# A change to a kernel

A Trainium2 kernel in raw Bass. Each change is traced through the code before it is run; then its result is given, and at the end why.

## The inputs

From the reference program:

~~~python
D_MODEL = 1024
BATCH = 1
SEQ = 2048
DEPTH = 1
MIX_WIDTH = D_MODEL
ATT_WIDTH = MIX_WIDTH // 2
CONV_WIDTH = MIX_WIDTH - ATT_WIDTH
ATT_HEADS = 4
ATT_DH = ATT_WIDTH // (2 * ATT_HEADS)
ATT_VH = 2 * ATT_DH
CONV_GROUPS = 8
CONV_K = 3
D_FF = ((8 * D_MODEL // 3 + 255) // 256) * 256
N_BUCKETS = 32
MAX_DISTANCE = 128
Q_BLOCK = 128
EPS = 1e-6
IN_WIDTH = 3 * ATT_WIDTH + 3 * CONV_WIDTH
kernel_name = 'hybrid_diffattn_shortconv_encoder'
_drawn_inputs = setup_inputs
def setup_inputs(seed: int = 0) -> dict:
    key = jax.random.key(seed)
    ks = jax.random.split(key, 20)
    f32 = jnp.float32
    nrm = lambda k, shape, scale: jax.random.normal(k, shape, f32) * scale
    return {
        'x': jax.random.normal(ks[0], (BATCH, SEQ, D_MODEL), f32),
        'norm_mix_g': 1.0 + nrm(ks[1], (DEPTH, D_MODEL), 0.02),
        'w_in': nrm(ks[2], (DEPTH, D_MODEL, IN_WIDTH), D_MODEL ** -0.5),
        'lambda_q1': nrm(ks[3], (DEPTH, ATT_DH), 0.1),
        'lambda_k1': nrm(ks[4], (DEPTH, ATT_DH), 0.1),
        'lambda_q2': nrm(ks[5], (DEPTH, ATT_DH), 0.1),
        'lambda_k2': nrm(ks[6], (DEPTH, ATT_DH), 0.1),
        'subln_g': 1.0 + nrm(ks[7], (DEPTH, ATT_VH), 0.02),
        'rel_bias': nrm(ks[8], (N_BUCKETS, ATT_HEADS), 0.5),
        'conv_w': nrm(ks[9], (DEPTH, CONV_K, CONV_WIDTH), CONV_K ** -0.5),
        'w_out': nrm(ks[10], (DEPTH, MIX_WIDTH, D_MODEL), MIX_WIDTH ** -0.5),
        'norm_ffn_g': 1.0 + nrm(ks[11], (DEPTH, D_MODEL), 0.02),
        'w_gate': nrm(ks[12], (DEPTH, D_MODEL, D_FF), D_MODEL ** -0.5),
        'w_up': nrm(ks[13], (DEPTH, D_MODEL, D_FF), D_MODEL ** -0.5),
        'w_down': nrm(ks[14], (DEPTH, D_FF, D_MODEL), D_FF ** -0.5),
        'final_g': 1.0 + nrm(ks[15], (D_MODEL,), 0.02),
    }
def setup_inputs(seed=0):
    import zlib
    import numpy as np
    out = dict(_drawn_inputs(seed))
    spreads = {}
    factors = {'lambda_q1': 4.691,
     'lambda_k1': 3.414,
     'lambda_q2': 8.0,
     'subln_g': 5.848,
     'norm_ffn_g': 4.87,
     'final_g': 2.859}
    for name, (base, spread) in spreads.items():
        noise = np.random.default_rng([zlib.crc32(name.encode()), seed]).standard_normal(out[name].shape)
        drawn = base * np.exp(spread * noise) if base else spread * noise
        out[name] = __import__('jax').numpy.asarray(drawn.astype(out[name].dtype))
    for name, factor in factors.items():
        out[name] = (out[name] * factor).astype(out[name].dtype)
    return out
~~~

## The kernel

This version passes the check below. Parts that the changes do not touch are left out, as marked.

~~~python
from contextlib import ExitStack
import concourse.bass as bass
from concourse import mybir
from concourse.alu_op_type import AluOpType as ALU
FP32 = mybir.dt.float32
F32R = mybir.dt.float32r
ACT = mybir.ActivationFunctionType
AXIS = mybir.AxisListType
P = 128
BANK = 512
SEQ, D = 2048, 1024
HEADS, DH = 4, 64
D_FF = 2816
EPS = 1e-6
LAM_INIT = 0.2
# ... lines 16 to 21 stand in the diff
F_CHUNKS = D_FF // P
TILES = SEQ // 2 // P
HALF = SEQ // 2
NEAR = 3 * P
LOWEST = -3.0e38
REACH = 256
def build(nc, x, norm_mix_g, w_in, lambda_q1, lambda_k1, lambda_q2, lambda_k2, subln_g, rel_bias, conv_w,
# ... lines 29 to 34 stand in the diff
    w_in_v = w_in[0].rearrange("(kt p) n -> p kt n", p=P)
    x_rows = x[0]
    with ExitStack() as kept:
        def sem(name):
            return kept.enter_context(nc.semaphore(name))
        def keep(name, shape, dt=FP32):
            return kept.enter_context(nc.sbuf_tensor(name, shape, dt))
        identity = keep("identity", [P, P])
        neg_half = keep("neg_half", [P, 4])
        bias_edges = keep("bias_edges", [P, HEADS, 2])
        neg_lambda = keep("neg_lambda", [P, 1])
# ... lines 46 to 71 stand in the diff
        rel_loaded, gain_loaded, const_loaded = map(sem, ("rel_loaded", "gain_loaded", "const_loaded"))
        identity_ready, rel_ready, bias_mm, bias_out, bias_stored = map(
            sem, ("identity_ready", "rel_ready", "bias_mm", "bias_out", "bias_stored"))
        lam_summed, lam_exped, lam_step = map(sem, ("lam_summed", "lam_exped", "lam_step"))
        w_loaded = [sem(f"w_loaded_{i}") for i in range(3)]
        x_loaded = [sem(f"x_loaded_{i}") for i in range(2)]
        w_hi_ready = sem("w_hi_ready")
        w_lo_ready = sem("w_lo_ready")
        sumsq_ready, mean_ready, rstd_ready = map(sem, ("sumsq_ready", "mean_ready", "rstd_ready"))
        u_ready = sem("u_ready")
        turned = sem("turned")
# ... lines 83 to 132 stand in the diff
        neg_max_ready, exp_ready, recip_ready, ratio_ready, scaled, mixed_ready = map(
            sem, ("neg_max_ready", "exp_ready", "recip_ready", "ratio_ready", "scaled", "mixed_ready"))
# ... lines 135 to 138 left out
        def exists(h, t, ahead=0):
            return not isinstance(h, int) or 0 <= 16 * h + t + ahead < 16 * HEADS
# ... lines 141 to 151 left out
        def turned_bank(h, t, index):
            return tile_turned[:, (groups_before(0, 16 * h + t if isinstance(h, int) else t) + index) % 2]
        def window_slice(t, half):
# ... lines 155 to 172 stand in the diff
        def back_buf(name, shape, dt=FP32, stack=back):
            return stack.enter_context(nc.sbuf_tensor(name, shape, dt))
        z_lo = ExitStack()
        z_t_lo = back_buf("z_t_lo", [P, KT, HALF], F32R, z_lo)
# ... lines 177 to 179 left out
        rows = back_buf("rows", [P, TILES, D])
# ... lines 181 to 224 left out
        block = kept.enter_context(nc.Block())
        @block.sync
        def _(sp):
            def load_weights(triple, r, column):
                sp.wait_ge(w_lo_ready, 3 * triple + r + 1)
                sp.dma_start(w_raw[:, r], w_in_v[:, :, bass.ds(column, P)]).then_inc(w_loaded[r], 16)
            def load_x(sb, j):
                sp.wait_ge(u_ready, 4 * sb + j + 1)
                rows = x_rows[sb * BANK + j * P:sb * BANK + (j + 1) * P, :] if isinstance(sb, int) else x_rows[bass.ds(sb * BANK + j * P, P), :]
# ... lines 234 to 244 left out
            for i, vec in enumerate((lambda_q1, lambda_k1, lambda_q2, lambda_k2)):
                sp.dma_start(lam_in[:, i], vec[0:1, :].to_broadcast([P, DH])).then_inc(const_loaded, 16)
            with nc.allow_non_contiguous_dma(reason="a few hundred elements, once"):
                sp.dma_start(subln_col[:, :], subln_g.rearrange("a p -> p a")).then_inc(const_loaded, 16)
                for g in range(CONV_GROUPS):
# ... lines 250 to 257 stand in the diff
                if not first:
                    store_first(sb - 1, 2)
# ... lines 260 to 264 left out
            store_first(SB - 2, 2)
            for r in range(3):
                load_weights(1, r, 3 * P + P * r)
# ... lines 268 to 284 stand in the diff
                    sp.dma_start(conv_dram[bass.ds(P * g, P), sb * BANK:(sb + 1) * BANK],
                                 conv_y[:, sb * BANK:(sb + 1) * BANK]).then_inc(conv_stored, 16)
            with sp.Fori(0, CONV_GROUPS - 1) as g:
                for r in range(3):
                    load_weights(g + QKV_TRIPLES + 1, r, P * g + CONV_FIRST[r] + P)
# ... lines 290 to 326 stand in the diff
                    load_v(head, tt)
                if t in (8, 9) and exists(h, 16):
                    sp.wait_ge(group_turned, groups_before(h, t - 2))
                    load_v(h + 1, t - 8)
                if t == 10 and exists(h, 16):
                    sp.wait_ge(window_ready, 3 * h + 2)
                    load_near(h + 1)
                if t % 4 == 3 and exists(h, t, -11):
                    sp.wait_ge(att_ready, 4 * h + t // 4 - 2 + 1)
# ... lines 336 to 345 stand in the diff
                for t in LATER:
                    attention_step(h, t)
            for t in LATER:
                attention_step(HEADS - 1, t)
            sp.wait_ge(att_stored, 16 + 16 * 16)
            def load_rows(half, i):
                sp.wait_ge(out_stored[i], 16 * half + 16)
                sp.dma_start(rows[:, i], x_rows[bass.ds(half * HALF + i * P, P), :]).then_inc(rows_loaded[i], 16)
# ... lines 354 to 394 left out
        def _(pool):
# ... lines 396 to 398 left out
            nc.gpsimd.affine_select(out=identity[:, :], in_=identity[:, :], compare_op=ALU.not_equal, fill=1.0,
                                    base=0, pattern=[[-1, P]], channel_multiplier=1).then_inc(identity_ready, 1)
# ... lines 401 to 424 left out
            with pool.Fori(0, 2) as half:
                for n in range(2):
                    for i in range(TILES):
                        pool.wait_ge(row_mean_ready, 2 * TILES * half + TILES * n + i + 1)
# ... lines 429 to 443 stand in the diff
                if isinstance(sb, int):
                    at = slice(sb * BANK + j * P, sb * BANK + (j + 1) * P)
                else:
                    nc.scalar.activation(carrier[:, j % 2:j % 2 + 1], identity[:, 0:1], ACT.Copy)
                    at = bass.ds(sb * BANK + j * P, P)
                nc.scalar.activation(u_t[0][:, :, at], u_turned[:, j % 2], ACT.Copy).then_inc(u_hi_ready, 1)
# ... lines 450 to 457 stand in the diff
                bias_vec = stage[:, h * BANK:(h + 1) * BANK]
                act.wait_ge(bias_mm, h + 1)
                nc.scalar.activation(bias_vec, projected[:, h * BANK:(h + 1) * BANK], ACT.Copy).then_inc(bias_out, 1)
                nc.scalar.activation(bias_edges[:, h], projected[:, h * BANK:(h + 1) * BANK:2 * REACH - 1],
                                     ACT.Copy).then_inc(bias_out, 1)
                act.wait_ge(bias_out, 2 * h + 1)
                act.dma_start(bias_dram[h], bias_vec).then_inc(bias_stored, 16)
# ... lines 465 to 487 left out
            with act.Fori(1, SB - 1) as sb:
                turn_next_block(sb, False)
            evacuate_first(SB - 2, 2)
# ... lines 491 to 505 stand in the diff
                    act.wait_ge(piece_ready, 12 * g + 12 * QKV_TRIPLES + 4 * r + 4)
                    split_weights(g + QKV_TRIPLES + 1, r)
            def fill_near(h):
                act.wait_ge(near_loaded, 16 * h + 16)
                nc.scalar.activation(window[:, HALF:HALF + NEAR], near_stage[:, :], ACT.Copy).then_inc(window_ready, 1)
            def fill_far(h, side):
# ... lines 512 to 528 stand in the diff
                nc.scalar.activation(rows, rows, ACT.Exp, bias=neg_max[:, t % 2, part:part + 1],
                                     accum_out=exp_sum[:, part, t % 16:t % 16 + 1]).then_inc(exp_ready, 1)
            def split_group(h, t, index):
                tile, q = step_groups(h, t)[index]
                act.wait_ge(group_turned, groups_before(h, t) + index + 1)
                if tile is None:
                    dst = v_part[0][:, 4 * q:4 * q + 4]
                else:
                    dst = a_t[0][:, 4 * q:4 * q + 4, tile % 4 * P:(tile % 4 + 1) * P]
                nc.scalar.activation(dst, turned_bank(h, t, index), ACT.Copy).then_inc(group_hi, 1)
            def attention_step(h, t):
# ... lines 540 to 547 left out
                for what in ACT_ORDER[t % 4].split():
# ... lines 549 to 552 left out
                    if what[0] == "g" and int(what[1]) < groups:
                        split_group(h, t, int(what[1]))
                    if what == "o" and exists(h, t, -8):
                        act.wait_ge(o_ready, 4 * h + t // 4 - 1)
                        if not exists(h, t):
# ... lines 558 to 580 stand in the diff
            fill_far(0, 0)
            for t in PROLOGUE:
# ... lines 583 to 632 left out
            with act.Fori(0, 2) as half:
# ... lines 634 to 658 left out
                store_out(half, TILES - 3)
                store_out(half, TILES - 2)
# ... lines 661 to 666 stand in the diff
            dve.sem_inc(conv_evacuated, 4)
            dve.sem_inc(conv_stored, 16)
            dve.wait_ge(rel_loaded, 32)
            nc.vector.tensor_copy(rel_wide[:, :, :], rel_sb[:, :].rearrange("p (h o) -> p h o", o=1)
# ... lines 671 to 678 stand in the diff
                                        ALU.mult, ALU.add).then_inc(mean_ready, 1)
            def scale_x(sb, j):
                dve.wait_ge(rstd_ready, 4 * sb + j + 1)
                if not isinstance(sb, int) or j >= 2:
                    dve.wait_ge(turned, 4 * sb + j + 1)
                nc.vector.scalar_tensor_tensor(u_tile[:, j % 2], x_tile[:, j % 2], rstd[:, j:j + 1],
                                               mix_gain[:, :], ALU.mult, ALU.mult).then_inc(u_ready, 1)
            def split_u(sb, j):
                dve.wait_ge(u_hi_ready, 4 * sb + j + 1)
# ... lines 688 to 708 stand in the diff
            dve.wait_ge(const_loaded, 16 * N_CONST)
            nc.vector.tensor_scalar(subln_col[:, :], subln_col[:, :], 1.0 - LAM_INIT, None, ALU.mult)
            for i in range(2):
                nc.vector.tensor_tensor_reduce(out=lam_in[:, 2 * i], in0=lam_in[:, 2 * i], in1=lam_in[:, 2 * i + 1],
                                               op0=ALU.mult, op1=ALU.add, scale=1.0, scalar=0.0,
                                               accum_out=lam_sum[:, i:i + 1]).then_inc(lam_summed, 1)
            dve.wait_ge(lam_exped, 1)
# ... lines 716 to 727 stand in the diff
                    if r == 2:
                        dve.wait_ge(conv_evacuated, 4 + 12 * g + 8)
                        dve.wait_ge(conv_stored, 16 + 64 * g)
                        nc.vector.tensor_scalar(conv_y[:, :], stage[:, :], taps_of(g, 1), None, ALU.mult).then_inc(conv_step, 1)
                        dve.wait_ge(conv_step, 3 * g + 1)
                        nc.vector.scalar_tensor_tensor(conv_y[:, 1:SEQ], stage[:, 0:SEQ - 1], taps_of(g, 0),
                                                       conv_y[:, 1:SEQ], ALU.mult, ALU.add).then_inc(conv_step, 1)
# ... lines 735 to 738 left out
                    for sb in range(SB):
                        piece = slice(sb * BANK, (sb + 1) * BANK)
# ... lines 741 to 743 left out
                        elif r == 1:
                            dve.wait_ge(conv_evacuated, 4 + 12 * g + sb + 1)
                            nc.vector.tensor_tensor(stage[:, piece], projected[:, piece], stage[:, piece],
                                                    ALU.mult).then_inc(conv_evacuated, 1)
                        else:
                            nc.vector.tensor_tensor(conv_y[:, piece], projected[:, piece], conv_y[:, piece],
                                                    ALU.mult).then_inc(conv_evacuated, 1)
                    if not last:
                        split_weights(g + QKV_TRIPLES + 1, r)
            def taps_of(g, k):
# ... lines 754 to 783 stand in the diff
                                               in1=window[:, window_slice(t, half)], op0=ALU.add, op1=ALU.max,
                                               scale=1.0, scalar=LOWEST, accum_out=row_max[:, part, half:half + 1]).then_inc(bias_added, 1)
            def maximum(h, t, part):
                dve.wait_ge(bias_added, 2 + 64 * h + 4 * t + 2 * part + 2)
                nc.vector.reduce_max(neg_max[:, t % 2, part:part + 1], row_max[:, part], AXIS.X, negate=True).then_inc(neg_max_ready, 1)
            def split_group(h, t, index):
                tile, q = step_groups(h, t)[index]
                if tile is None:
                    at, parts = (slice(None), slice(4 * q, 4 * q + 4)), v_part
                else:
                    at, parts = (slice(None), slice(4 * q, 4 * q + 4), slice(tile % 4 * P, (tile % 4 + 1) * P)), a_t
                dve.wait_ge(group_hi, groups_before(h, t) + index + 1)
                nc.vector.tensor_tensor(parts[1][at], turned_bank(h, t, index), parts[0][at].bitcast(FP32), ALU.subtract).then_inc(group_lo, 1)
            def attention_step(h, t):
# ... lines 798 to 804 left out
                for what in DVE_ORDER[t % 4].split():
# ... lines 806 to 811 left out
                    if what == "r" and exists(h, t, -1):
                        tb, slot = (t - 1) % 16, (t - 1) % 2
# ... lines 814 to 816 left out
                        nc.vector.scalar_tensor_tensor(ratio[:, slot:slot + 1], exp_sum[:, 0, tb:tb + 1], neg_lambda[:, :],
                                                       recip_1[:, slot:slot + 1], ALU.mult, ALU.mult).then_inc(ratio_ready, 1)
                    if what == "h" and exists(h, t, -9):
                        back = (t // 4 - 2) % 4
                        dve.wait_ge(o_mean_ready, 4 * h + t // 4 - 1)
                        nc.vector.scalar_tensor_tensor(head_mean[:, :], sum_0_sq[:, 4 * back:4 * back + 4], EPS, o_norm[:, 0:4],
                                                       ALU.mult, ALU.add).then_inc(head_mean_ready, 1)
                    if what == "a" and exists(h, t, -11):
                        dve.wait_ge(spread_ready, 4 * h + t // 4 - 1)
# ... lines 826 to 843 stand in the diff
            with dve.Fori(0, HEADS - 1) as h:
                for t in LATER:
# ... lines 846 to 848 left out
            dve.sem_inc(m_lo_ready, 4)
            dve.sem_inc(y_added, 2)
# ... lines 851 to 866 left out
            def norm_rows(half, n, i):
                dve.wait_ge(row_rstd_ready, 2 * TILES * half + TILES * n + i + 1)
                gain, dst, done = ((ffn_gain, z_tile[:, i % 2], z_ready), (out_gain, rows[:, i], out_ready))[n]
# ... lines 870 to 944 left out
        def _(pe):
# ... lines 946 to 1008 left out
            def turn_group(h, t, index):
# ... lines 1010 to 1015 left out
                for i in range(4):
                    if tile is None:
                        src = v_stage[:, q % 2, i * P:(i + 1) * P]
                    else:
                        src = exp_0[:, tile % 4, (4 * q + i) * P:(4 * q + i + 1) * P]
# ... lines 1021 to 1027 left out
                if e == 7:
                    last.then_inc(o_ready, 1)
            def units(h, t, ahead, n):
# ... lines 1031 to 1039 stand in the diff
                for what in PE_ORDER[t % 4].split():
                    n = int(what[1:] or 0)
                    if what[0] in "sS":
# ... lines 1043 to 1056 left out
                    if what == "R" and exists(h, t, -10):
                        pe.wait_ge(head_rstd_ready, 4 * h + t // 4 - 1)
                        for j in range(4):
                            last = nc.tensor.matmul(o_norm[:, j * P:(j + 1) * P], head_rstd[:, j:j + 1].to_broadcast([P, P]), identity[:, :],
                                                    start=True, stop=True)
                        last.then_inc(spread_ready, 1)
                for index in range(PE_ORDER[t % 4].count("g"), groups):
                    turn_group(h, t, index)
            pe.wait_ge(w_lo_ready, 3 + 24)
            for what in PE_ORDER[3].split():
                if what[0] == "S":
                    units(0, 0, 0, int(what[1:]))
            for t in PROLOGUE:
                attention_step(0, t)
            with pe.Fori(0, HEADS - 1) as h:
                for t in LATER:
                    attention_step(h, t)
            for t in LATER:
                attention_step(HEADS - 1, t)
            pe.sem_inc(y_ready, 2)
# ... lines 1077 to 1163 left out
~~~

## The check

Each version is built for the chip and then run in the instruction-level simulator with its race detector on. The run must end, and the outputs must be finite and agree with the reference within bounds. A version can fail by a data race, a semaphore race, a deadlock, NaN or inf, wrong values, a read of memory that it has not written, or a refusal by the build. The simulator fills memory that was never written with NaN and refuses most reads of bytes that still belong to an earlier tile.

## Change 1, to the kernel above

~~~diff
--- before.py
+++ after.py
@@ -16,6 +16,7 @@
 KT = D // P
 SB = SEQ // BANK
 QKV_TRIPLES = 4
+QK_TILES = 8
 CONV_GROUPS = SEQ // 4 // P
 CONV_FIRST = (2048, 2560, 1536)
 KEY_TILES = SEQ // P
@@ -29,6 +30,7 @@
           w_out, norm_ffn_g, w_gate, w_up, w_down, final_g, bucket_onehot, out):
     projected_dram = nc.dram_tensor("projected_t", (16, P, SEQ), FP32, kind="Internal").ap()
     qkv_dram = projected_dram[4:16]
+    qk_lo_dram = nc.dram_tensor("projected_qk_lo_t", (QK_TILES, P, SEQ), FP32, kind="Internal").ap()
     conv_dram = projected_dram[0:4].rearrange("g p s -> (g p) s")
     att_dram = nc.dram_tensor("att_t", (D // 2, SEQ), FP32, kind="Internal").ap()
     bias_dram = nc.dram_tensor("bias_vectors", (HEADS, P, 2 * REACH), FP32, kind="Internal").ap()
@@ -46,26 +48,28 @@
         subln_col = keep("subln_col", [P, 1])
         carrier = keep("carrier", [P, 4])
         front = ExitStack()
-        def buf(name, shape, dt=FP32):
-            return front.enter_context(nc.sbuf_tensor(name, shape, dt))
-        x_tile = buf("x_tile", [P, 2, D])
-        u_tile = buf("u_tile", [P, 2, D])
-        mix_gain = buf("mix_gain", [P, D])
-        u_t = [buf(f"u_t_{n}", [P, KT, SEQ], F32R) for n in ("hi", "lo")]
-        w_raw = buf("w_raw", [P, 3, KT, P])
-        w_part = [buf(f"w_part_{n}", [P, 3, KT, P], F32R) for n in ("hi", "lo")]
-        stage = buf("stage", [P, SEQ])
-        conv_y = buf("conv_y", [P, SEQ])
-        taps = buf("taps", [P, CONV_GROUPS, 3])
-        sumsq = buf("sumsq", [P, 4])
-        mean_eps = buf("mean_eps", [P, 4])
-        rstd = buf("rstd", [P, 4])
-        onehot = buf("onehot", [32, 2 * REACH])
-        rel_sb = buf("rel_sb", [32, HEADS])
-        rel_wide = buf("rel_wide", [32, HEADS, P])
-        lam_in = buf("lam_in", [P, 4, DH])
-        lam_sum = buf("lam_sum", [P, 2])
-        lam_exp = buf("lam_exp", [P, 2])
+        base = (nc.sbuf_base + 63) // 64 * 64
+        def placed(offset, name, shape, dt=FP32):
+            return nc.alloc_sbuf_tensor_at(name, shape, dt, offset=base + offset)
+        x_tile = placed(0, "x_tile", [P, 2, D])
+        u_tile = placed(8192, "u_tile", [P, 2, D])
+        mix_gain = placed(16384, "mix_gain", [P, D])
+        u_t = [placed(20480 + 65536 * n, f"u_t_{'hi' if n == 0 else 'lo'}", [P, KT, SEQ], F32R) for n in range(2)]
+        w_raw = placed(151552, "w_raw", [P, 3, KT, P])
+        w_part = [placed(163840 + 12288 * n, f"w_part_{'hi' if n == 0 else 'lo'}", [P, 3, KT, P], F32R) for n in range(2)]
+        stage = placed(188416, "stage", [P, SEQ])
+        conv_y = placed(196608, "conv_y", [P, SEQ])
+        onehot = placed(204800, "onehot", [32, 2 * REACH])
+        rel_wide = placed(206848, "rel_wide", [32, HEADS, P])
+        lam_in = placed(208896, "lam_in", [P, 4, DH])
+        taps = placed(209920, "taps", [P, CONV_GROUPS, 3])
+        sumsq = placed(209984, "sumsq", [P, 4])
+        mean_eps = placed(210016, "mean_eps", [P, 4])
+        rstd = placed(210048, "rstd", [P, 4])
+        rel_sb = placed(210080, "rel_sb", [32, HEADS])
+        lam_sum = placed(210112, "lam_sum", [P, 2])
+        lam_exp = placed(210144, "lam_exp", [P, 2])
+        first_lo = [stage[:, 3 * BANK:], conv_y[:, 2 * BANK:3 * BANK], conv_y[:, 3 * BANK:]]
         projected = front.enter_context(nc.psum_tensor("projected", [P, 4 * BANK], FP32))
         u_turned = front.enter_context(nc.psum_tensor("u_turned", [P, 2, KT, P], FP32))
         front.close()
@@ -83,50 +87,45 @@
         u_hi_ready = sem("u_hi_ready")
         u_lo_ready = sem("u_lo_ready")
         piece_ready = sem("piece_ready")
+        piece_hi_ready = sem("piece_hi_ready")
         piece_staged = sem("piece_staged")
         stored = [sem(f"stored_{i}") for i in range(4)]
+        lo_stored = [sem(f"lo_stored_{i}") for i in range(4)]
         conv_evacuated = sem("conv_evacuated")
         conv_step = sem("conv_step")
         conv_stored = sem("conv_stored")
         N_CONST = 4 + 1 + CONV_GROUPS
         mid = ExitStack()
-        def mid_buf(name, shape, dt=FP32):
-            return mid.enter_context(nc.sbuf_tensor(name, shape, dt))
-        exp_1 = mid_buf("exp_1", [P, 2, SEQ])
-        q_stage = mid_buf("q_stage", [P, 2, BANK])
-        a_t = [mid_buf(f"a_t_{n}", [P, KEY_TILES, BANK], F32R) for n in ("hi", "lo")]
-        k_sum = mid_buf("k_sum", [P, 2, 2, SEQ], F32R)
-        q_part = [mid_buf(f"q_part_{n}", [P, 2, 2, BANK], F32R) for n in ("hi", "lo")]
-        v_part = [mid_buf(f"v_part_{n}", [P, KEY_TILES, P], F32R) for n in ("hi", "lo")]
-        exp_0 = mid_buf("exp_0", [P, 4, SEQ])
-        window = mid_buf("window", [P, 2 * HALF + NEAR])
-        k_stage = mid_buf("k_stage", [P, 2, BANK])
-        v_stage = mid_buf("v_stage", [P, 2, BANK])
-        near_stage = mid_buf("near_stage", [P, NEAR])
-        o_t = mid_buf("o_t", [P, BANK])
-        o_sq = mid_buf("o_sq", [P, BANK])
-        att_out = mid_buf("att_out", [P, BANK])
-        mean_col = mid_buf("mean_col", [P, 1])
-        row_max = mid_buf("row_max", [P, 2, 2])
-        neg_max = mid_buf("neg_max", [P, 2, 2])
-        exp_sum = mid_buf("exp_sum", [P, 2, 16])
-        sum_0_sq = mid_buf("sum_0_sq", [P, 16])
-        recip_1 = mid_buf("recip_1", [P, 2])
-        ratio = mid_buf("ratio", [P, 2])
-        head_mean = mid_buf("head_mean", [P, 4])
-        head_rstd = mid_buf("head_rstd", [P, 4])
-        wait_pad = mid_buf("wait_pad", [P, 4])
+        k_sum = placed(0, "k_sum", [P, 2, 2, SEQ], F32R)
+        a_t = [placed(32768 + 32768 * n, f"a_t_{'hi' if n == 0 else 'lo'}", [P, KEY_TILES, BANK], F32R) for n in range(2)]
+        exp_0 = placed(98304, "exp_0", [P, 4, SEQ])
+        v_part = [placed(131072 + 8192 * n, f"v_part_{'hi' if n == 0 else 'lo'}", [P, KEY_TILES, P], F32R) for n in range(2)]
+        o_t = placed(147456, "o_t", [P, BANK])
+        o_sq = placed(149504, "o_sq", [P, BANK])
+        q_part = [placed(159744 - 8192 * n, f"q_part_{'hi' if n == 0 else 'lo'}", [P, 2, 2, BANK], F32R) for n in range(2)]
+        window = placed(167936, "window", [P, 2 * HALF + NEAR])
+        exp_1 = placed(177664, "exp_1", [P, 2, SEQ])
+        att_out = placed(194048, "att_out", [P, BANK])
+        v_stage = placed(202240, "v_stage", [P, 2, BANK])
+        near_stage = placed(206336, "near_stage", [P, NEAR])
+        mean_col = placed(210176, "mean_col", [P, 1])
+        row_max = placed(210208, "row_max", [P, 2, 2])
+        neg_max = placed(210240, "neg_max", [P, 2, 2])
+        exp_sum = placed(210272, "exp_sum", [P, 2, 16])
+        sum_0_sq = placed(210400, "sum_0_sq", [P, 16])
+        recip_1 = placed(210464, "recip_1", [P, 2])
+        ratio = placed(210496, "ratio", [P, 2])
+        head_mean = placed(210528, "head_mean", [P, 4])
+        head_rstd = placed(210560, "head_rstd", [P, 4])
+        wait_pad = placed(210592, "wait_pad", [P, 4])
         scores = mid.enter_context(nc.psum_tensor("scores", [P, 2, HALF], FP32))
         tile_turned = mid.enter_context(nc.psum_tensor("tile_turned", [P, 2, 4, P], FP32))
         o_sum = mid.enter_context(nc.psum_tensor("o_sum", [P, BANK], FP32))
         o_norm = mid.enter_context(nc.psum_tensor("o_norm", [P, BANK], FP32))
         mid.close()
-        q_loaded, k_loaded, near_loaded, att_stored = map(sem, ("q_loaded", "k_loaded", "near_loaded", "att_stored"))
-        first_k_loaded = sem("first_k_loaded")
+        k_loaded, near_loaded, att_stored = map(sem, ("k_loaded", "near_loaded", "att_stored"))
+        q_loaded = [sem(f"q_loaded_{i}") for i in range(2)]
         v_loaded = [sem(f"v_loaded_{i}") for i in range(2)]
-        q_hi_ready, k_hi_ready = sem("q_hi_ready"), sem("k_hi_ready")
-        q_ready = sem("q_ready")
-        k_ready = sem("k_ready")
         window_ready = sem("window_ready")
         scores_ready = sem("scores_ready")
         bias_added = sem("bias_added")
@@ -155,18 +154,20 @@
             start = HALF * half + 15 * P - P * (t % 16) - (14 * P - HALF)
             start = min(max(start, 0), HALF + NEAR)
             return slice(start, start + HALF)
+        def weight_scale(triple, r):
+            return DH ** -0.5 if isinstance(triple, int) and 3 * triple + r < HEADS else 1.0
         PROLOGUE, LATER = range(0, 8), range(8, 24)
-        K_LOAD_STEPS, K_SPLIT_STEPS = (8, 9, 11, 12), (9, 11, 12, 14)
+        K_LOAD_STEPS = (8, 9, 11, 12)
         PE_ORDER = ("s1 g0 g1 s2 s3 g2 g3 M",
                     "s0 s1 g0 g1 s2 g2 e0 s3 e1 g3 e2",
                     "s0 e3 g0 s1 g1 e4 s2 s3 e5 g2 R",
                     "s0 e6 g0 s1 g1 s2 g2 e7 s3 g3 g4 S0")
         ACT_ORDER = ("x1 g0 o g1 x0 g2 g3",
-                     "x1 g0 q g1 g2 x0 g3",
+                     "x1 g0 g1 g2 x0 g3",
                      "x1 g0 g1 x0 g2",
                      "x1 g0 g1 g2 x0 g3 g4")
         DVE_ORDER = ("b0 r b1 m0 g0 g1 b2 b3 g2 m1 g3",
-                     "b0 r g0 h b1 g1 m0 b2 g2 b3 q m1 g3",
+                     "b0 r g0 h b1 g1 m0 b2 g2 b3 m1 g3",
                      "b0 r b1 m0 g0 b2 g1 b3 m1 g2",
                      "a b0 r g0 b1 m0 g1 g2 b2 b3 m1 g3 g4")
         back = ExitStack()
@@ -250,8 +251,9 @@
                     sp.dma_start(taps[:, g], conv_w[0, :, g * P:(g + 1) * P].rearrange("k p -> p k")).then_inc(const_loaded, 16)
             def store_first(sb, r):
                 sp.wait_ge(piece_staged, 3 + 3 * sb + r + 1)
-                dst = qkv_dram[r, :, sb * BANK:(sb + 1) * BANK] if isinstance(sb, int) else qkv_dram[r, :, bass.ds(sb * BANK, BANK)]
-                sp.dma_start(dst, stage[:, r * BANK:(r + 1) * BANK]).then_inc(stored[r], 16)
+                rows = slice(sb * BANK, (sb + 1) * BANK) if isinstance(sb, int) else bass.ds(sb * BANK, BANK)
+                sp.dma_start(qkv_dram[r, :, rows], stage[:, r * BANK:(r + 1) * BANK]).then_inc(stored[r], 16)
+                sp.dma_start(qk_lo_dram[r, :, rows], first_lo[r]).then_inc(lo_stored[r], 16)
             def next_block(sb, first):
                 for j in range(4):
                     load_x(sb + 1, j)
@@ -268,17 +270,17 @@
             for r in range(3):
                 store_first(SB - 1, r)
             def store_qkv(t, r):
+                tile = 3 * t + r
                 for sb in range(SB):
+                    piece = slice(sb * BANK, (sb + 1) * BANK)
                     sp.wait_ge(piece_staged, 3 + 12 * t + 4 * r + sb + 1)
-                    sp.dma_start(qkv_dram[bass.ds(3 * t + r, 1), :, sb * BANK:(sb + 1) * BANK],
-                                 stage[:, sb * BANK:(sb + 1) * BANK]).then_inc(stored[sb], 16)
-            with sp.Fori(1, QKV_TRIPLES - 1) as t:
+                    sp.dma_start(qkv_dram[tile, :, piece], stage[:, piece]).then_inc(stored[sb], 16)
+                    if tile < QK_TILES:
+                        sp.dma_start(qk_lo_dram[tile, :, piece], conv_y[:, piece]).then_inc(lo_stored[sb], 16)
+            for t in range(1, QKV_TRIPLES):
                 for r in range(3):
-                    load_weights(t + 1, r, 3 * P * t + 3 * P + P * r)
+                    load_weights(t + 1, r, 3 * P * t + 3 * P + P * r if t + 1 < QKV_TRIPLES else CONV_FIRST[r])
                     store_qkv(t, r)
-            for r in range(3):
-                load_weights(QKV_TRIPLES, r, CONV_FIRST[r])
-                store_qkv(QKV_TRIPLES - 1, r)
             def store_conv(g):
                 for sb in range(SB):
                     sp.wait_ge(conv_evacuated, 4 + 12 * g + 8 + sb + 1)
@@ -290,37 +292,43 @@
                 store_conv(g)
             for sb in range(SB):
                 sp.wait_ge(stored[sb], 16 + 16 * ((4 if sb < 3 else 0) + 9))
-            for half in range(2):
-                sp.dma_start(q_stage[half * DH:(half + 1) * DH], qkv_dram[0, :, 0:BANK].rearrange("(c r) s -> r c s", c=2)
-                             ).then_inc(q_loaded, 16)
-                sp.dma_start(exp_1[half * DH:(half + 1) * DH], qkv_dram[HEADS].rearrange("(c r) s -> r c s", c=2)
-                             ).then_inc(first_k_loaded, 16)
-            store_conv(CONV_GROUPS - 1)
-            sp.wait_ge(conv_stored, 16 + 64 * CONV_GROUPS)
-            sp.wait_ge(bias_stored, 16 * HEADS)
-            sp.wait_ge(piece_ready, 12 * QKV_TRIPLES + 12 * CONV_GROUPS)
-            sp.wait_ge(u_lo_ready, 2 + 4 * SB)
-            def load_q(h, b):
-                sp.wait_ge(q_ready, 4 * h + b + 1)
-                for half in range(2):
-                    src = qkv_dram[bass.ds(h + b // 4, 1), :, (b % 4) * BANK:(b % 4 + 1) * BANK]
-                    sp.dma_start(q_stage[half * DH:(half + 1) * DH], src.rearrange("o (c r) s -> r (o c) s", c=2)).then_inc(q_loaded, 16)
+                sp.wait_ge(lo_stored[sb], 16 + 16 * ((4 if sb < 3 else 0) + 5))
+            def load_q(block):
+                h, b = block
+                for n, src in enumerate((qkv_dram, qk_lo_dram)):
+                    piece = src[bass.ds(h + b // 4, 1), :, (b % 4) * BANK:(b % 4 + 1) * BANK].rearrange("o (c r) s -> r (o c) s", c=2)
+                    for half in range(2):
+                        sp.dma_start(q_part[n][half * DH:(half + 1) * DH, b % 2].bitcast(FP32), piece).then_inc(q_loaded[b % 2], 16)
             def load_k(h, j):
-                sp.wait_ge(k_ready, 4 * h + j + 1)
-                for half in range(2):
-                    src = qkv_dram[bass.ds(h + HEADS, 1), :, j * BANK:(j + 1) * BANK]
-                    sp.dma_start(k_stage[half * DH:(half + 1) * DH], src.rearrange("o (c r) s -> r (o c) s", c=2)).then_inc(k_loaded, 16)
+                for n, src in enumerate((qkv_dram[HEADS:2 * HEADS], qk_lo_dram[HEADS:2 * HEADS])):
+                    piece = src[bass.ds(h, 1), :, j * BANK:(j + 1) * BANK].rearrange("o (c r) s -> r (o c) s", c=2)
+                    slot = k_sum[n * DH:(n + 1) * DH, bass.ds(h % 2, 1), :, j * BANK:(j + 1) * BANK]
+                    sp.dma_start(slot.rearrange("p o c s -> p (o c) s").bitcast(FP32), piece).then_inc(k_loaded, 16)
             def load_v(h, j):
                 sp.dma_start(v_stage[:, j % 2], qkv_dram[bass.ds(h + 2 * HEADS, 1), :, j * BANK:(j + 1) * BANK]).then_inc(v_loaded[j % 2], 16)
             def load_near(h):
                 row = bias_dram[bass.ds(h, 1), 0, 0:1]
                 sp.dma_start(near_stage[:, :], bass.AP(row.tensor, row.offset + P, [[2 * REACH - 1, P], [1, NEAR]])).then_inc(near_loaded, 16)
+            sp.wait_ge(u_lo_ready, 2 + 4 * SB)
+            sp.wait_ge(turned, 2 + 4 * SB)
+            for j in range(4):
+                load_k(0, j)
+            sp.wait_ge(w_lo_ready, 3 + 24)
+            load_q((0, 0))
+            store_conv(CONV_GROUPS - 1)
+            sp.wait_ge(bias_stored, 16 * HEADS)
+            load_near(0)
+            sp.wait_ge(piece_ready, 12 * QKV_TRIPLES + 12 * CONV_GROUPS)
+            load_q((0, 1))
+            sp.wait_ge(conv_stored, 16 + 64 * CONV_GROUPS)
+            load_v(0, 0)
+            load_v(0, 1)
             def attention_step(h, t):
                 tt = t % 16
                 head = h + t // 16
-                if t % 4 == 3 and exists(h, t, 5):
-                    load_q(h, t // 4 + 2)
                 if t in K_LOAD_STEPS and exists(h, 16):
+                    if t == K_LOAD_STEPS[0]:
+                        sp.wait_ge(scores_ready, 64 * h + 4 * t)
                     load_k(h + 1, K_LOAD_STEPS.index(t))
                 if tt in (2, 3) and exists(h, t):
                     sp.wait_ge(group_turned, groups_before(h, t + 1))
@@ -336,10 +344,9 @@
                     back = t // 4 - 2
                     sp.dma_start(att_dram[bass.ds(P * h + P * (back // 4), P), (back % 4) * BANK:(back % 4 + 1) * BANK],
                                  att_out[:, :]).then_inc(att_stored, 16)
-            load_near(0)
-            load_v(0, 0)
-            load_v(0, 1)
-            load_q(0, 1)
+                if t % 4 == 3 and exists(h, t, 5):
+                    sp.wait_ge(scores_ready, 64 * h + 4 * t + 4)
+                    load_q((h, t // 4 + 2))
             for t in PROLOGUE:
                 attention_step(0, t)
             with sp.Fori(0, HEADS - 1) as h:
@@ -429,15 +436,16 @@
                         nc.gpsimd.tensor_tensor(row_rstd[:, i:i + 1], row_mean[:, i:i + 1], neg_half[:, 0:1], ALU.pow).then_inc(row_rstd_ready, 1)
         @block.scalar
         def _(act):
-            act.sem_inc(piece_staged, 3)
             for i in range(4):
                 act.sem_inc(stored[i], 16)
             def split_weights(triple, r):
                 act.wait_ge(w_loaded[r], 16 * triple + 16)
-                nc.scalar.activation(w_part[0][:, r], w_raw[:, r], ACT.Copy).then_inc(w_hi_ready, 1)
+                nc.scalar.activation(w_part[0][:, r], w_raw[:, r], ACT.Copy, scale=weight_scale(triple, r)).then_inc(w_hi_ready, 1)
             def square(sb, j):
                 act.wait_ge(x_loaded[j % 2], 32 * sb + 16 * (j // 2) + 16)
-                nc.scalar.activation(conv_y[:, (j % 2) * D:(j % 2 + 1) * D], x_tile[:, j % 2], ACT.Square,
+                if not isinstance(sb, int) or sb or j:
+                    act.wait_ge(sumsq_ready, 4 * sb + j)
+                nc.scalar.activation(conv_y[:, 0:D], x_tile[:, j % 2], ACT.Square,
                                      accum_out=sumsq[:, j:j + 1]).then_inc(sumsq_ready, 1)
             def split_u(sb, j):
                 act.wait_ge(turned, 2 + 4 * sb + j + 1)
@@ -450,8 +458,8 @@
             def evacuate_first(sb, r):
                 act.wait_ge(piece_ready, 3 * sb + r + 1)
                 act.wait_ge(stored[r], 16 * sb + 16)
-                nc.scalar.activation(stage[:, r * BANK:(r + 1) * BANK], projected[:, r * BANK:(r + 1) * BANK],
-                                     ACT.Copy).then_inc(piece_staged, 1)
+                nc.scalar.activation(stage[:, r * BANK:(r + 1) * BANK].bitcast(F32R), projected[:, r * BANK:(r + 1) * BANK],
+                                     ACT.Copy).then_inc(piece_hi_ready, 1)
             square(0, 0)
             square(0, 1)
             for h in range(HEADS):
@@ -491,15 +499,20 @@
             for r in range(3):
                 evacuate_first(SB - 1, r)
                 split_weights(1, r)
-            def evacuate(t, r):
+            def split_piece(t, r):
                 for sb in range(SB):
                     act.wait_ge(piece_ready, 12 * t + 4 * r + sb + 1)
                     act.wait_ge(stored[sb], 16 + 16 * ((4 if sb < 3 else 0) - 3) + 48 * t + 16 * r)
-                    nc.scalar.activation(stage[:, sb * BANK:(sb + 1) * BANK], projected[:, sb * BANK:(sb + 1) * BANK],
-                                         ACT.Copy).then_inc(piece_staged, 1)
-            with act.Fori(1, QKV_TRIPLES) as t:
+                    if (t, r, sb) == (1, 0, 3):
+                        act.wait_ge(lo_stored[0], 16 + 64)
+                    nc.scalar.activation(stage[:, sb * BANK:(sb + 1) * BANK].bitcast(F32R), projected[:, sb * BANK:(sb + 1) * BANK],
+                                         ACT.Copy).then_inc(piece_hi_ready, 1)
+            for t in range(1, QKV_TRIPLES):
                 for r in range(3):
-                    evacuate(t, r)
+                    if 3 * t + r < QK_TILES:
+                        split_piece(t, r)
+                    else:
+                        act.wait_ge(piece_ready, 12 * t + 4 * r + 4)
                     split_weights(t + 1, r)
             with act.Fori(0, CONV_GROUPS - 1) as g:
                 for r in range(3):
@@ -512,17 +525,6 @@
                 at = HALF + NEAR if side else 0
                 nc.scalar.activation(window[:, at:at + HALF], bias_edges[:, bass.ds(h, 1), side].to_broadcast([P, HALF]),
                                      ACT.Copy).then_inc(window_ready, 1)
-            def split_q(h, b):
-                act.wait_ge(q_loaded, 128 * h + 32 * b + 32)
-                nc.scalar.activation(q_part[0][:, b % 2], q_stage[:, :, :], ACT.Copy, scale=DH ** -0.5).then_inc(q_hi_ready, 1)
-            def split_first_k(j):
-                nc.scalar.activation(k_sum[:, 0, :, j * BANK:(j + 1) * BANK], exp_1[:, :, j * BANK:(j + 1) * BANK],
-                                     ACT.Copy).then_inc(k_hi_ready, 1)
-            def split_k(h, j):
-                act.wait_ge(k_loaded, 128 * (h - 1) + 32 * j + 32)
-                nc.scalar.activation(carrier[:, 3:4], identity[:, 0:1], ACT.Copy)
-                nc.scalar.activation(k_sum[:, bass.ds(h % 2, 1), :, j * BANK:(j + 1) * BANK], k_stage[:, :, :],
-                                     ACT.Copy).then_inc(k_hi_ready, 1)
             def exponential(h, t, part):
                 rows = exp_0[:, t % 4] if part == 0 else exp_1[:, t % 2]
                 act.wait_ge(neg_max_ready, 32 * h + 2 * t + part + 1)
@@ -558,23 +560,13 @@
                             act.wait_ge(att_ready, 4 * h + t // 4 - 2)
                         nc.scalar.activation(o_t[:, :], o_sum[:, :], ACT.Copy)
                         nc.scalar.activation(o_sq[:, :], o_sum[:, :], ACT.Square).then_inc(o_sq_ready, 1)
-                    if what == "q" and exists(h, t, 3):
-                        split_q(h, t // 4 + 1)
                 for index in range(ACT_ORDER[t % 4].count("g"), groups):
                     split_group(h, t, index)
-                if t in K_SPLIT_STEPS and exists(h, 16):
-                    split_k(h + 1, K_SPLIT_STEPS.index(t))
                 if t == 15 and exists(h, 16):
                     act.wait_ge(bias_added, 2 + 64 * h + 4 * 14)
                     nc.scalar.activation(carrier[:, 1:2], identity[:, 0:1], ACT.Copy)
                     fill_far(h + 1, 1)
             act.wait_ge(piece_ready, 12 * QKV_TRIPLES + 12 * CONV_GROUPS)
-            split_q(0, 0)
-            act.wait_ge(first_k_loaded, 32)
-            for j in range(4):
-                split_first_k(j)
-            act.wait_ge(conv_stored, 16 + 64 * CONV_GROUPS)
-            act.wait_ge(conv_evacuated, 4 + 12 * CONV_GROUPS)
             act.wait_ge(w_lo_ready, 3 + 24)
             fill_far(0, 1)
             fill_near(0)
@@ -661,6 +653,9 @@
                 store_out(half, TILES - 1)
         @block.vector
         def _(dve):
+            dve.sem_inc(piece_staged, 3)
+            for i in range(4):
+                dve.sem_inc(lo_stored[i], 16)
             dve.sem_inc(w_lo_ready, 3)
             dve.sem_inc(u_ready, 2)
             dve.sem_inc(u_lo_ready, 2)
@@ -671,8 +666,8 @@
                                   .to_broadcast([32, HEADS, P])).then_inc(rel_ready, 1)
             def split_weights(triple, r):
                 dve.wait_ge(w_hi_ready, 3 * triple + r + 1)
-                nc.vector.tensor_tensor(w_part[1][:, r], w_raw[:, r], w_part[0][:, r].bitcast(FP32),
-                                        ALU.subtract).then_inc(w_lo_ready, 1)
+                nc.vector.scalar_tensor_tensor(w_part[1][:, r], w_raw[:, r], weight_scale(triple, r), w_part[0][:, r].bitcast(FP32),
+                                               ALU.mult, ALU.subtract).then_inc(w_lo_ready, 1)
             def mean(sb, j):
                 dve.wait_ge(sumsq_ready, 4 * sb + j + 1)
                 nc.vector.tensor_scalar(mean_eps[:, j:j + 1], sumsq[:, j:j + 1], 1.0 / D, EPS,
@@ -688,21 +683,35 @@
                 at = slice(j * P, (j + 1) * P) if isinstance(sb, int) else bass.ds(sb * BANK + j * P, P)
                 nc.vector.tensor_tensor(u_t[1][:, :, at], u_turned[:, j % 2], u_t[0][:, :, at].bitcast(FP32),
                                         ALU.subtract).then_inc(u_lo_ready, 1)
-            def norm_block(sb, between):
+            def split_first(sb, r):
+                dve.wait_ge(piece_hi_ready, 3 * sb + r + 1)
+                dve.wait_ge(lo_stored[r], 16 * sb + 16)
+                nc.vector.tensor_tensor(first_lo[r].bitcast(F32R), projected[:, r * BANK:(r + 1) * BANK], stage[:, r * BANK:(r + 1) * BANK],
+                                        ALU.subtract).then_inc(piece_staged, 1)
+            def norm_block(sb, between=None, pieces=()):
                 mean(sb, 0)
                 mean(sb, 1)
                 scale_x(sb, 0)
                 scale_x(sb, 1)
                 mean(sb, 2)
+                if 2 in pieces:
+                    split_first(sb - 2, 2)
+                if 0 in pieces:
+                    split_first(sb - 1, 0)
                 split_u(sb, 0)
-                between(0)
+                if between:
+                    between(0)
                 scale_x(sb, 2)
                 mean(sb, 3)
                 split_u(sb, 1)
-                between(1)
+                if between:
+                    between(1)
                 scale_x(sb, 3)
+                if 1 in pieces:
+                    split_first(sb - 1, 1)
                 split_u(sb, 2)
-                between(2)
+                if between:
+                    between(2)
                 split_u(sb, 3)
             dve.wait_ge(gain_loaded, 16)
             norm_block(0, lambda r: split_weights(0, r))
@@ -716,12 +725,33 @@
             nc.vector.tensor_tensor(lam_sum[:, 0:1], lam_exp[:, 1:2], lam_exp[:, 0:1], ALU.subtract).then_inc(lam_step, 1)
             dve.wait_ge(lam_step, 1)
             nc.vector.tensor_scalar(neg_lambda[:, :], lam_sum[:, 0:1], -LAM_INIT, None, ALU.add).then_inc(lam_step, 1)
-            with dve.Fori(1, SB) as sb:
-                norm_block(sb, lambda r: None)
+            norm_block(1, pieces=(0, 1))
+            with dve.Fori(2, SB) as sb:
+                norm_block(sb, pieces=(0, 1, 2))
+            split_first(SB - 2, 2)
             for r in range(3):
+                split_first(SB - 1, r)
                 split_weights(1, r)
-            with dve.Fori(1, QKV_TRIPLES) as t:
+            def split_piece(t, r):
+                tile = 3 * t + r
+                for sb in range(SB):
+                    piece = slice(sb * BANK, (sb + 1) * BANK)
+                    if tile < QK_TILES:
+                        dve.wait_ge(piece_hi_ready, 12 * t + 4 * r + sb + 1)
+                        if (t, r) == (1, 0):
+                            for n in range(3):
+                                dve.wait_ge(lo_stored[n], 16 + 64)
+                        else:
+                            dve.wait_ge(lo_stored[sb], 16 + 16 * ((4 if sb < 3 else 0) - 3) + 48 * t + 16 * r)
+                        nc.vector.tensor_tensor(conv_y[:, piece].bitcast(F32R), projected[:, piece], stage[:, piece],
+                                                ALU.subtract).then_inc(piece_staged, 1)
+                    else:
+                        dve.wait_ge(piece_ready, 12 * t + 4 * r + sb + 1)
+                        dve.wait_ge(stored[sb], 16 + 16 * ((4 if sb < 3 else 0) - 3) + 48 * t + 16 * r)
+                        nc.vector.tensor_copy(stage[:, piece], projected[:, piece]).then_inc(piece_staged, 1)
+            for t in range(1, QKV_TRIPLES):
                 for r in range(3):
+                    split_piece(t, r)
                     split_weights(t + 1, r)
             def conv_group(g, last):
                 for r in range(3):
@@ -754,30 +784,18 @@
                 return taps[:, bass.ds(g, 1), k] if not isinstance(g, int) else taps[:, g, k:k + 1]
             for sb in range(SB):
                 dve.wait_ge(stored[sb], 16 + 16 * ((4 if sb < 3 else 0) + 9))
+                dve.wait_ge(lo_stored[sb], 16 + 16 * ((4 if sb < 3 else 0) + 5))
             with dve.Fori(0, CONV_GROUPS - 1) as g:
                 conv_group(g, False)
             conv_group(CONV_GROUPS - 1, True)
-            dve.sem_inc(q_ready, 1)
-            dve.sem_inc(k_ready, 1)
             dve.sem_inc(bias_added, 2)
             dve.sem_inc(group_lo, 2)
             dve.sem_inc(att_stored, 16)
-            def split_q(h, b):
-                dve.wait_ge(q_hi_ready, 4 * h + b + 1)
-                nc.vector.scalar_tensor_tensor(q_part[1][:, b % 2], q_stage[:, :, :], DH ** -0.5,
-                                               q_part[0][:, b % 2].bitcast(FP32), ALU.mult, ALU.subtract).then_inc(q_ready, 1)
-            def split_first_k(j):
-                upper = k_sum[DH:P, 0, :, j * BANK:(j + 1) * BANK]
-                dve.wait_ge(k_hi_ready, j + 1)
-                nc.vector.tensor_tensor(upper, exp_1[DH:P, :, j * BANK:(j + 1) * BANK], upper.bitcast(FP32),
-                                        ALU.subtract).then_inc(k_ready, 1)
-            def split_k(h, j):
-                upper = k_sum[DH:P, bass.ds(h % 2, 1), :, j * BANK:(j + 1) * BANK]
-                dve.wait_ge(k_hi_ready, 4 * h + j + 1)
-                nc.vector.tensor_tensor(upper, k_stage[DH:P, :, :], upper.bitcast(FP32), ALU.subtract).then_inc(k_ready, 1)
             def add_bias(h, t, unit):
                 part, half = divmod(unit, 2)
                 rows = exp_0[:, t % 4] if part == 0 else exp_1[:, t % 2]
+                if (t, unit) == (0, 2):
+                    dve.wait_ge(conv_stored, 16 + 64 * CONV_GROUPS)
                 dve.wait_ge(scores_ready, 64 * h + 4 * t + unit + 1)
                 nc.vector.memset(wait_pad[:, unit:unit + 1], 0.0)
                 nc.vector.tensor_tensor_reduce(out=rows[:, half * HALF:(half + 1) * HALF], in0=scores[:, unit % 2],
@@ -826,18 +844,10 @@
                         dve.wait_ge(att_stored, 64 * h + 16 * (t // 4 - 2) + 16)
                         nc.vector.scalar_tensor_tensor(att_out[:, :], o_t[:, :], subln_col[:, :], o_norm[:, :],
                                                        ALU.mult, ALU.mult).then_inc(att_ready, 1)
-                    if what == "q" and exists(h, t, 3):
-                        split_q(h, t // 4 + 1)
                 for index in range(DVE_ORDER[t % 4].count("g"), groups):
                     split_group(h, t, index)
-                if t in K_SPLIT_STEPS and exists(h, 16):
-                    split_k(h + 1, K_SPLIT_STEPS.index(t))
             dve.wait_ge(piece_ready, 12 * QKV_TRIPLES + 12 * CONV_GROUPS)
-            split_q(0, 0)
-            for j in range(4):
-                split_first_k(j)
             dve.wait_ge(conv_evacuated, 4 + 12 * CONV_GROUPS)
-            dve.wait_ge(conv_stored, 16 + 64 * CONV_GROUPS)
             nc.vector.memset(mean_col[:, :], 1.0 / P)
             for t in PROLOGUE:
                 attention_step(0, t)
@@ -1031,9 +1041,9 @@
                 tile = t + ahead
                 if exists(h, tile):
                     if n == 0 and tile % 4 == 0:
-                        pe.wait_ge(q_ready, 1 + 4 * h + tile // 4 + 1)
+                        pe.wait_ge(q_loaded[tile // 4 % 2], 64 * (2 * h + tile // 8 + 1))
                     if n == 0 and tile % 16 == 0:
-                        pe.wait_ge(k_ready, 1 + 4 * (h + tile // 16) + 4)
+                        pe.wait_ge(k_loaded, 128 * (h + tile // 16 + 1))
                     score_unit(h, tile, n)
             def attention_step(h, t):
                 groups = len(step_groups(h, t))
~~~

### Trace

1. Hunks in order.
 - Constants and DRAM: `QK_TILES = 8` and a new `qk_lo_dram` of 8 tiles.
 - Front and mid SBUF buffers get fixed offsets through `placed`. `first_lo` aliases `stage` and `conv_y`. `q_stage` and `k_stage` go.
 - Semaphores: `piece_hi_ready` and `lo_stored` are new, `q_loaded` becomes a pair, and the q/k split semaphores go.
 - `weight_scale` folds `DH ** -0.5` into the q weights.
 - SP stores hi and lo parts, then loads `q_part` and `k_sum` directly.
 - ACT writes only hi parts. `square` uses `conv_y[:, 0:D]`. The q/k splits and two conv waits go.
 - DVE gains `split_first` and `split_piece`, loses the q/k splits, and gets a `conv_stored` wait in `add_bias`.
 - PE waits on `q_loaded` and `k_loaded`.

2. Front layout. `u_t` is 20480..86016 and 86016..151552, `w_raw` ends at 163840, and the `w_part` pair ends at 188416. `stage` ends at 196608, `conv_y` at 204800, `onehot` at 206848, `rel_wide` at 208896 and `lam_in` at 209920. The small columns end at 210152. Nothing overlaps within this phase.

3. Mid layout. `k_sum` 0..32768, `a_t` to 98304, `exp_0` to 131072, `v_part` to 147456, `o_t` and `o_sq` to 151552. `q_part` lo is 151552..159744 and hi 159744..167936. `window` (9728 bytes) ends at 177664, `exp_1` at 194048, `att_out` at 196096. `v_stage` is 202240..206336, `near_stage` ends at 207872, and the columns run 210176..210608. These are disjoint. The printed kept tensors are 512+16+32+4+4+16 = 584 bytes, so about 211.3 KB even with padding, below about 212,800. How `alloc_sbuf_tensor_at` interacts with the later stack is not printed.

4. Is the q scale right? `3 * triple + r < HEADS` selects tiles 0..3, the q tiles. ACT writes hi of `0.125 * w`, and DVE computes `w * 0.125 - hi`. The factor is a power of two, so the scaling is exact. The QKV loops are now Python loops, so `triple` is an int there.

5. Do the lo pieces in the first blocks hit live bytes? `first_lo[0]` is `stage[:, 3 * BANK:]`, and the others are `conv_y[:, 1024:2048]`. `square` now writes only columns 0..1023. Bias vector 3 also sat in `stage` bank 3, so its DMA must end first. DVE `split_first(0, 0)` follows `piece_hi_ready`, hence ACT's `evacuate_first(0, 0)`, which itself overwrites bias vector 0. Any `bias_stored` wait of ACT is in hidden lines. The four DMAs share that semaphore, and the Trainium skill's DMA page says a shared count identifies a landed transfer only at its full total; a sound wait there covers vector 3 as well.

6. Counts at triple 1, r = 0. After four blocks `piece_hi_ready` is 12, and DVE asks 12+0+sb+1 = 13..16. ACT asks `stored[sb]` for 16+16+48 = 80 when sb<3, equal to the credit plus four stores. For sb=3 it asks 16, plus `lo_stored[0]` 80, which protects bank 3. DVE asks 80 of `lo_stored[0..2]`. A middle trip, tile 7 (t=2, r=1): 16+16+96+16 = 144 = credit + 4 + 4 stores. `lo_stored[3]` is 16-48+96+16 = 80 = credit + 4. At the end SP and DVE ask 16+16*9 = 160 for sb<3, or 96; five tiles 3..7 give this.

7. Tiles 8..11 have no hi part. ACT only waits and DVE copies into `stage` after `stored`. `piece_staged` still gains one per piece, 3+12+36 in all. For earlier tiles it now follows both readers of `projected`, so PE cannot overwrite early.

8. Norm-loop order. `norm_block(1)` takes pieces 0 and 1; each later block takes r=2 of block sb-2 first; the tail takes `split_first(SB - 2, 2)` and then block 3. This matches `store_first(sb - 1, 2)` inside SP's next block. PE's interleaving is hidden; the printed lines show no cycle.

9. First loads. `load_k(0, j)` writes bytes 0..16383, `x_tile` and `u_tile`. `turned` at 18 means all 16 transposes read `u_tile`, and they followed `scale_x`. `load_q((0, 0))` covers `w_raw` bytes in both parts; `w_lo_ready` 27 ends those reads. Block 1's hi part covers `w_part`, and `piece_ready` 96 ends PE's reads. `near_stage` covers `onehot` and `rel_wide`; `bias_stored` 64 follows every `bias_mm`. `v_stage` covers `conv_y`; `conv_stored` 272 comes first.

10. Data and counts. Hi goes to partitions 0..63 of `k_sum` and lo to 64..127, as the old subtraction on `DH:P` left them. Each `q_part` holds its part twice. A q block is four DMAs, 64: tile 0 asks 64, tile 4 asks 64 of the other, tile 8 asks 128, tile 16 asks 192. A head's k is eight DMAs, 128, matching `128 * (h + tile // 16 + 1)`.

11. Reuse. At t=3 SP waits for scores 16, so tiles 0..3 are done before block 2 overwrites slot 0. The previous load on that semaphore was consumed by those tiles. At t=8 it waits for 32, so head h-1 no longer uses the other k slot and `u_t` is dead. The q load at the end of step 3 precedes PE's need in step 7, so there is no cycle. At t=23, block 7 gives head h+1, block 3.

12. What orders PE's first scores after DVE's last conv reads? `scores` plausibly shares banks with `projected`. The old `q_ready` came from DVE after `conv_group(CONV_GROUPS - 1, True)`. The new `load_k(0, j)` and `load_q((0, 0))` wait for no final evacuation. What remains is `dve.sem_inc(bias_added, 2)`, after that group in DVE order. `score_unit` is hidden; a wait on this two-unit credit is natural for its two slots. The Trainium skill's PSUM page warns that an increment on a sequencer instruction is not a completion signal. So this is the sharpest doubt. Unit 0 touches the first half of `scores`, whose pieces DVE finishes before piece 3. The printed lines do not show PE's wait.

13. Other removed waits. ACT dropped `conv_stored` and `conv_evacuated`; its first writes go to `window`, over `w_part`, covered by `piece_ready` 96 and `w_lo_ready` 27. `exp_1` over `stage` is written first by DVE, after its own `conv_evacuated` 52 and `conv_stored` 272.

14. Operands. The subtractions in `split_first` and `split_piece` read one PSUM and one SBUF input, which is legal. The q and k DMAs bitcast the SBUF side to FP32, and the DRAM side is FP32, so no cast arises; the values were already rounded when written as F32R.

15. Every printed count and overlay closes. The riskiest access is PE's first `scores` write, resting on the `bias_added` credit issued after the last conv group. No printed line convicts it, so a pass is slightly likelier, with a data race there as the main alternative.

Verdict before the run: it passes the check (chance of passing: 56 in 100).

### Result

The version failed with a data race.

~~~text
RaceCondition: Single-core race (core 0)
WRITE(u_t_lo_53) without proper synchronization with prior op READ(u_t_lo_53) which is PE instruction #78, but this WRITE is only synchronized with PE instructions through #68.
Prior Instruction I-5222 :  PE Matmult out=[dt.float32@projected_set+512:[[2048, 128], [1, 512]]] in=[dt.float32r@u_t_lo_53_set:R[PE_tmp_5104][[16384, 128], [1, 512]], dt.float32r@w_part_hi_55_set+1024:[[3072, 128], [1, 128]]] start_tensor_calc=False stop_tensor_calc=False tile_size=(128, 128) tile_position=(0, 0) 
Current Instruction I-2740 : DVE TensorTensor wait:S[u_hi_ready]>=5 out=[dt.float32r@u_t_lo_53_set:[[16384, 128], [2048, 8], [1, 128]]] in=[dt.float32@u_turned_set:[[2048, 128], [1, 1024]], dt.float32@u_t_hi_52_set:[[16384, 128], [2048, 8], [1, 128]]] op=AluOpType.subtract  update:S[u_lo_ready]++1
~~~

## Trying a fix

DVE writes `u_t_lo` while PE matmul #78 may still read it; PE is known only through #68. The current instruction's `u_hi_ready` >= 5 equals 4 * 1 + 0 + 1: `split_u(1, 0)`. Its output carries no offset, so it writes columns 0..127. Block 1 starts at 512. The integer branch, `slice(j * P, (j + 1) * P)`, omits `sb * BANK`, harmless while block 0 alone used it. `norm_block(1, pieces=(0, 1))` set it off by replacing a loop trip: block 1 now lands on block 0, and 512..1023 get no lo part. The repair needs the address, not a wait, which would leave wrong values. `scale_x` has the same block-0 shortcut: integer 1 skips its `turned` wait for j = 0 and 1. `split_u(0, 3)` covers that indirectly; the direct wait returns.

~~~diff
--- before.py
+++ after.py
@@ -675,5 +675,5 @@
             def scale_x(sb, j):
                 dve.wait_ge(rstd_ready, 4 * sb + j + 1)
-                if not isinstance(sb, int) or j >= 2:
+                if not isinstance(sb, int) or sb or j >= 2:
                     dve.wait_ge(turned, 4 * sb + j + 1)
                 nc.vector.scalar_tensor_tensor(u_tile[:, j % 2], x_tile[:, j % 2], rstd[:, j:j + 1],
@@ -681,5 +681,5 @@
             def split_u(sb, j):
                 dve.wait_ge(u_hi_ready, 4 * sb + j + 1)
-                at = slice(j * P, (j + 1) * P) if isinstance(sb, int) else bass.ds(sb * BANK + j * P, P)
+                at = slice(sb * BANK + j * P, sb * BANK + (j + 1) * P) if isinstance(sb, int) else bass.ds(sb * BANK + j * P, P)
                 nc.vector.tensor_tensor(u_t[1][:, :, at], u_turned[:, j % 2], u_t[0][:, :, at].bitcast(FP32),
                                         ALU.subtract).then_inc(u_lo_ready, 1)
~~~

With the offset, `split_u(1, j)` writes 512 + 128 * j onward, the columns ACT uses for the hi part, and block 0 stays untouched. The restored waits ask `turned` 5 and 6, already reached through `split_u(0, 3)`, so they add no cycle. Space and counts do not change. The run stopped early, so later faults may be hidden, above all PE's first `scores` writes against the last conv reads. A pass is more likely than not. Chance of passing: 66 in 100.

The patched version failed with a data race.

~~~text
PsumBankConflict: PSUM bank conflict (core 0): PE WRITE(scores) and the earlier DVE READ(projected) both use PSUM bank 0, partitions 0-31, and nothing orders them: the earlier instruction is DVE instruction #185 and engine PE is only synchronized with DVE instructions through #184. Two engines may not access one 2048-byte PSUM bank within the same 32-partition quadrant at the same time, reads included and whether or not their bytes overlap (here partitions 0-127 on DVE and 0-127 on PE): the bank is one single-ported RAM per partition and the hardware does not arbitrate. On trn2 the NEFF runs to completion and NRT reports TRAINIUM_NC_ERROR_TYPE_PSUM_COLLISION (NRT_EXEC_COMPLETED_WITH_ERR, code 1004), a colliding read can return corrupted data and a colliding Activation or DVE write is mostly dropped; measured for every pairing of a PE write, an Activation read or write and a DVE read or write in one block, clean across quadrants and across banks. Order the two with a semaphore wait, or put them on different banks. (neuron-cc's scheduler fences such pairs, in a pass concourse does not 
~~~

### A second try, on top of the first

The first fault is gone; one it hid now shows. PE writes `scores` in bank 0 while DVE #185 may still read `projected` there; PE is ordered only through #184. The message is cut after "concourse does not". #185 is likely `conv_group`'s last multiply of piece 0. Before the change PE's score units waited on `q_ready` and `k_ready`, which DVE raised after `conv_group(CONV_GROUPS - 1, True)`. Now they wait on `q_loaded` and `k_loaded`; SP issues `load_q((0, 0))` and `load_k(0, j)` without waiting for those reads. `bias_added`'s credit is a bare `sem_inc`, no completion signal. PE needs DVE's attached count: four credits plus twelve per group, 4 + 12 * 4 = 52. One wait before the first unit covers all four shared banks; delaying the loads would cover them only indirectly.

~~~diff
--- before.py
+++ after.py
@@ -1074,4 +1074,5 @@
                     turn_group(h, t, index)
             pe.wait_ge(w_lo_ready, 3 + 24)
+            pe.wait_ge(conv_evacuated, 4 + 12 * CONV_GROUPS)
             for what in PE_ORDER[3].split():
                 if what[0] == "S":
~~~

The wait orders every `scores` write after DVE's final `projected` reads. DVE already waits for the same 52, so the count is reachable, and its last conv group needs only earlier stores and finished projections, no scores: no cycle. Space is unchanged. What remains is a later fault in attention, where most of the direct q and k loads and of the new overlays have not yet been exercised; their printed counts agree, so a pass is likely. Chance of passing: 80 in 100.

The patched version passed the check.

The patched version passes: both races are gone in the simulator; it was not run on a chip. The `conv_evacuated` wait cures the second race. Unit 0 fills banks 0 and 1, so 50 would do for it alone, but unit 1 fills banks 2 and 3 and needs 52. The one wait for 52 orders unit 0 after the last two multiplies as well. The `scale_x` edit adds order already present and was not tested alone. That #185 is piece 0's multiply was a reading marked likely. The wait inside `score_unit` stands in left-out lines, so that no other wait of PE supplied the order rests on the second message.

## Why change 1 failed

By the first message, a write must be ordered after an earlier read of the same bytes. `dve.Fori(1, SB)` kept `sb` symbolic, so only block 0 took the integer branch. By the second, two engines sharing a PSUM bank and quadrant need a wait, even where their bytes differ.

A chip would be harmed by the first fault on any schedule, by the code alone. Block 1's turned values lose block 0's hi part and replace block 0's lo part. Columns 512..1023 of `u_t_lo` are never written, yet later projections need them (not run).

The trace in hindsight. Step 8 missed the first fault. It checked `norm_block(1)` only for the order of `split_first` calls and never ran `split_u(1, 0)`. It assumed that peeling an iteration leaves the body unchanged. The slice is in a context line of the diff, and ACT's `split_u` uses `sb * BANK + j * P`, so the mismatch was visible.

Step 15 rests the pass on every printed count and overlay closing, but the first fault is neither, so that list did not support a pass. Step 9 also omits that `v_stage` covers part of `onehot`; the waits still cover it.

Step 12's doubt about the first `scores` write was sound: the first message does not name it, but the second run does, once the slice is right. Step 12 left it to a natural wait on the `bias_added` credit, and step 15 set it aside because no printed line convicts it. The printed loads and waits already lacked an order after the last conv reads, and step 12 itself noted that such a credit is no completion signal.

To carry over. When a change peels a hardware-loop iteration into a call with a Python integer, evaluate every `isinstance(sb, int)` branch in the callees at the new integer, since such a branch may be right only for 0. When it removes a semaphore, list every order that the semaphore carried, reuse of PSUM banks included, and find what now supplies each one that is still needed.
